# A change to a kernel

A Trainium2 kernel in raw Bass. Each change is traced through the code before it is run; then its result is given, and at the end why.

## The inputs

From the reference program:

~~~python
D_MODEL = 1024
BATCH = 1
SEQ = 256
DEPTH = 4
N_MIXERS = 3
FOX_HEADS = 16
FOX_HEAD_DIM = D_MODEL // FOX_HEADS
Q_BLOCK = 128
S5_GROUP = 16
S5_GROUPS = D_MODEL // S5_GROUP
S5_STATE = 64
SCAN_CHUNK = 128
POOL_WINDOWS = (2, 4, 8, 16)
POOL_GROUP = D_MODEL // len(POOL_WINDOWS)
D_FF = ((8 * D_MODEL + 3 * 256 - 1) // (3 * 256)) * 256
DN_ALPHA = (2.0 * DEPTH) ** 0.25
DN_BETA = (8.0 * DEPTH) ** -0.25
LN_EPS = 1e-5
N_FOX = (DEPTH + 2) // 3
N_S5 = (DEPTH + 1) // 3
N_POOL = DEPTH // 3
kernel_name = "fox_s5_pool_interleaved_deepnorm"
_drawn_inputs = setup_inputs
def setup_inputs(seed: int = 0) -> dict:
    key = jax.random.key(seed)
    ks = jax.random.split(key, 32)
    f32 = jnp.float32
    def nrm(k, shape, sc):
        return jax.random.normal(k, shape, f32) * sc
    d = D_MODEL
    a_im_base = math.pi * jnp.arange(S5_STATE, dtype=f32)
    return {
        "x": nrm(ks[0], (BATCH, SEQ, d), 1.0),
        "ln_g": 1.0 + nrm(ks[1], (DEPTH, 2, d), 0.02),
        "ln_b": nrm(ks[2], (DEPTH, 2, d), 0.02),
        "fox_w_qkv": nrm(ks[3], (N_FOX, d, 3 * d), d ** -0.5),
        "fox_w_f": nrm(ks[4], (N_FOX, d, FOX_HEADS), 0.1 * d ** -0.5),
        "fox_b_f": jax.random.uniform(ks[5], (N_FOX, FOX_HEADS), f32, 1.0, 6.0),
        "fox_w_o": nrm(ks[6], (N_FOX, d, d), DN_BETA * d ** -0.5),
        "s5_w_in": nrm(ks[7], (N_S5, d, d), d ** -0.5),
        "s5_a_re": -0.5 + nrm(ks[8], (N_S5, S5_GROUPS, S5_STATE), 0.01),
        "s5_a_im": a_im_base + nrm(ks[9], (N_S5, S5_GROUPS, S5_STATE), 0.01),
        "s5_log_dt": jax.random.uniform(ks[10], (N_S5, S5_GROUPS), f32, math.log(1e-3), math.log(1e-1)),
        "s5_b_re": nrm(ks[11], (N_S5, S5_GROUPS, S5_STATE, S5_GROUP), (2 * S5_GROUP) ** -0.5),
        "s5_b_im": nrm(ks[12], (N_S5, S5_GROUPS, S5_STATE, S5_GROUP), (2 * S5_GROUP) ** -0.5),
        "s5_c_re": nrm(ks[13], (N_S5, S5_GROUPS, S5_GROUP, S5_STATE), S5_STATE ** -0.5),
        "s5_c_im": nrm(ks[14], (N_S5, S5_GROUPS, S5_GROUP, S5_STATE), S5_STATE ** -0.5),
        "s5_d": nrm(ks[15], (N_S5, d), 1.0),
        "s5_w_glu": nrm(ks[16], (N_S5, d, 2 * d), DN_BETA * d ** -0.5),
        "s5_b_glu": nrm(ks[17], (N_S5, 2 * d), 0.02),
        "pool_w_in": nrm(ks[18], (N_POOL, d, d), d ** -0.5),
        "pool_w_grp": nrm(ks[19], (N_POOL, len(POOL_WINDOWS), POOL_GROUP, POOL_GROUP), POOL_GROUP ** -0.5),
        "pool_scale": 1.0 + nrm(ks[20], (N_POOL, d), 0.02),
        "pool_w_out": nrm(ks[21], (N_POOL, d, d), DN_BETA * d ** -0.5),
        "ffn_w1": nrm(ks[22], (DEPTH, d, D_FF), d ** -0.5),
        "ffn_w3": nrm(ks[23], (DEPTH, d, D_FF), d ** -0.5),
        "ffn_w2": nrm(ks[24], (DEPTH, D_FF, d), DN_BETA * D_FF ** -0.5),
    }
def setup_inputs(seed=0):
    import zlib
    import numpy as np
    out = dict(_drawn_inputs(seed))
    spreads = {}
    factors = {'fox_w_f': 37.087,
     's5_a_re': 64.0,
     's5_a_im': 64.0,
     's5_log_dt': 64.0,
     's5_b_re': 64.0,
     's5_b_im': 64.0,
     's5_c_re': 64.0,
     's5_c_im': 64.0,
     's5_b_glu': 28.294,
     'pool_scale': 76.324}
    for name, (base, spread) in spreads.items():
        noise = np.random.default_rng([zlib.crc32(name.encode()), seed]).standard_normal(out[name].shape)
        drawn = base * np.exp(spread * noise) if base else spread * noise
        out[name] = __import__('jax').numpy.asarray(drawn.astype(out[name].dtype))
    for name, factor in factors.items():
        out[name] = (out[name] * factor).astype(out[name].dtype)
    return out
~~~

## The kernel

This version passes the check below. Parts that the changes do not touch are left out, as marked.

~~~python
from contextlib import ExitStack
import numpy as np
import concourse.bass as bass
from concourse import mybir
F32 = mybir.dt.float32
F32R = mybir.dt.float32r
I32 = mybir.dt.int32
ALU = mybir.AluOpType
ACT = mybir.ActivationFunctionType
AX_X = mybir.AxisListType.X
P = 128
SEQ = 256
D = 1024
KC = D // P
TM = SEQ // P
HALF = 512
DEPTH = 4
D_FF = 2816
FCH = D_FF // P
HEADS, HD = 16, 64
# ... lines 21 to 25 left out
ALPHA = (2.0 * DEPTH) ** 0.25
LN_EPS = 1e-5
NEG = -1.0e30
RAW = 4
SPL = 4
# ... lines 31 to 36 stand in the diff
T_FFN = 3 * FCH
MIXERS = ("fox", "s5", "pool", "fox")
MIX_TILES = {"fox": T_FOX, "s5": T_S5, "pool": T_POOL}
# ... lines 40 to 47 left out
C_N = C_ID16 + GC
WIN_EDGE = SEQ
WIN_N = WIN_EDGE + P
# ... lines 51 to 55 left out
def constants():
# ... lines 57 to 67 left out
    for w, win in enumerate(WINDOWS):
        at = C_N + w * WIN_N
# ... lines 70 to 76 left out
def build(nc, t, layers=DEPTH, last_ffn=True):
    starts = []
    at = 0
    for l in range(layers):
        starts.append(at)
        at += MIX_TILES[MIXERS[l]] + T_FFN
    n_tiles = at
    n_ln = 2 * layers
    F0, S0 = starts[0] + T_FOX, starts[1]
# ... lines 86 to 91 stand in the diff
        place, before, held = [], [], {}
        for c in range(n_tiles):
            if c == QA_OUT:
                order = order[:2] + more[2:] + order[2:]
            if c == CT_LEFT:
                order = [p for p in order if p in first]
            if c == G0:
                order = first
            if c == CT_IN:
# ... lines 101 to 106 stand in the diff
            place.append(p)
            before.append(held.get(p))
            held[p] = c
        for c in (QA_OUT + 2, QA_OUT + 3, CT_IN, CT_IN + 1, CT_IN + 2, CT_IN + 3):
            before[c] = None
        return place, before
    place, before = ring()
    with ExitStack() as ctx:
        def sb(name, shape, dt=F32):
            return ctx.enter_context(nc.sbuf_tensor(name, shape, dt))
        def sem(name):
            return ctx.enter_context(nc.semaphore(name))
        def overlay(*specs):
            with ExitStack() as inner:
                return [inner.enter_context(nc.sbuf_tensor(n, s, d)) for n, s, d in specs]
        bank = [ctx.enter_context(nc.psum_tensor(f"bank{i}", [P, HALF], F32)) for i in range(8)]
# ... lines 123 to 137 left out
        raw = sb("raw", [P, RAW, D])
        whi = sb("whi", [P, SPL, D], F32R)
        wlo = sb("wlo", [P, SPL, D], F32R)
        x_tm = sb("x_tm", [P, TM, D])
        sb("before_x", [P, 112])
        with ExitStack() as inner:
            xboth = inner.enter_context(nc.sbuf_tensor("xboth", [P, KC, 2, SEQ], F32R))
        xhi, xlo = xboth[:, :, 0, :], xboth[:, :, 1, :]
# ... lines 146 to 149 left out
        silu = sb("silu", [P, SEQ])
        hval = sb("hval", [P, SEQ])
        with ExitStack() as inner:
            hhi = inner.enter_context(nc.sbuf_tensor("hhi", [P, 2, SEQ], F32R))
            hlo = inner.enter_context(nc.sbuf_tensor("hlo", [P, 2, SEQ], F32R))
        zg, = overlay(("zg", [HEADS, 4, SEQ], F32))
        sc_last, = overlay(("sc_last", [P, 2, 3 * P], F32))
        turn_sb = sb("turn_sb", [P, 2, HALF])
        _, h3hi, h3lo, h4hi, h4lo = overlay(("below_h3", [P, D], F32), ("h3hi", [P, SEQ], F32R), ("h3lo", [P, SEQ], F32R),
                                            ("h4hi", [P, SEQ], F32R), ("h4lo", [P, SEQ], F32R))
# ... lines 160 to 165 stand in the diff
                return h3hi[:, :], h3lo[:, :]
            if c == FCH - 1:
                return h4hi[:, :], h4lo[:, :]
            return hhi[:, c % 2, :], hlo[:, c % 2, :]
        ohi, olo = overlay(("ohi", [P, KC, SEQ], F32R), ("olo", [P, KC, SEQ], F32R))
        cosT, sinT = overlay(("cosT", [P, GROUPS, NBLK], F32), ("sinT", [P, GROUPS, NBLK], F32))
        sb("held", [P, 2 * KC * SEQ])
        ka, vt, sc, pT, ones, wf_hi, wf_lo = overlay(
            ("ka", [KQ, HEADS, SEQ], F32), ("vt", [P, TM, D], F32),
            ("sc", [P, 2, 3 * P], F32), ("pT", [P, 2, 3 * P], F32), ("ones", [HEADS, SEQ], F32),
            ("wf_hi", [P, KC, HEADS], F32R), ("wf_lo", [P, KC, HEADS], F32R))
        BT = sb("BT", [P, GROUPS, P])
        _, qa_first = overlay(("below_qa_first", [P, EXT * D], F32), ("qa_first", [KQ, HEADS, SEQ], F32))
# ... lines 179 to 183 left out
        one_row = xhi[:, 2, 0:P]
        dec = BT[:, 0:16, :].rearrange("p g n -> p (g n)")
        def ahead_at(l, step):
            return AHEAD if l > 0 else min(step // 3, 2) if step < PAIRS else min(2 + step - PAIRS, AHEAD)
        ext_hi, ext_lo = ext[:, :, 0, :], ext[:, :, 1, :]
# ... lines 189 to 204 stand in the diff
            return toepA[:, g, :] if g < GROUPS // 2 else BT[:, g - GROUPS // 4, :]
        def after_fox(n):
            return n >= 0 and n % 2 == 0 and MIXERS[n // 2] == "fox"
# ... lines 208 to 224 left out
        raw_landed = [sem(f"raw_landed{i}") for i in range(RAW)]
        w_hi, w_lo, w_used = sem("w_hi"), sem("w_lo"), sem("w_used")
        small_landed, cst_landed, prm_landed, id_landed = sem("small_landed"), sem("cst_landed"), sem("prm_landed"), sem("id_landed")
        qa0_rows = sem("qa0_rows")
        wfhi_sb, wflo_sb, gate_c, mag_ready = sem("wfhi_sb"), sem("wflo_sb"), sem("gate_c"), sem("mag_ready")
        later_landed, x_landed, bglu_landed = sem("later_landed"), [sem("x0_landed"), sem("x1_landed")], sem("bglu_landed")
        ones_set, bhi_sb, blo_sb = sem("ones_set"), sem("bhi_sb"), sem("blo_sb")
        acc_read = sem("acc_read")
        sub_done, zeros_set = sem("sub_done"), sem("zeros_set")
        var_ready, std_ready = sem("var_ready"), sem("std_ready")
        xn_ready = [sem("xn0_ready"), sem("xn1_ready")]
        up_ps, hT_ps = sem("up_ps"), sem("hT_ps")
        xnT_ready, xhi_ready, xT_ready = sem("xnT_ready"), sem("xhi_ready"), sem("xT_ready")
        gb_landed = sem("gb_landed")
# ... lines 239 to 244 stand in the diff
        v_sb, q_sb, k_sb = sem("v_sb"), sem("q_sb"), sem("k_sb")
        s_ps, s_sb, e_sb, p_sb = sem("s_ps"), sem("s_sb"), sem("e_sb"), sem("p_sb")
        pT_ps, pT_sb, o_ps, ohi_sb, olo_sb = sem("pT_ps"), sem("pT_sb"), sem("o_ps"), sem("ohi_sb"), sem("olo_sb")
        prm_act, prm_dve = sem("prm_act"), sem("prm_dve")
        lam_ready, zz_ready, bc_scaled, b0_copied, turns = sem("lam_ready"), sem("zz_ready"), sem("bc_scaled"), sem("b0_copied"), sem("turns")
        wb_ps, bt_sb, bt_made, m_ps, m_sb, m_d, m_st, zero_st, tables = (
            sem(n) for n in ("wb_ps", "bt_sb", "bt_made", "m_ps", "m_sb", "m_d", "m_st", "zero_st", "tables"))
        u_ps, ug0_sb, ug1_sb = sem("u_ps"), sem("ug0_sb"), sem("ug1_sb")
        tp_ld = [sem(f"tp_ld{j}") for j in range(4)]
        u0_sb, u1_sb, uT_ps, uT_sb = sem("u0_sb"), sem("u1_sb"), sem("uT_ps"), sem("uT_sb")
        u2_ld = [sem("u2_ld0"), sem("u2_ld1")]
        by_n_ps, by_n_sb, by_n_sw = sem("by_n_ps"), sem("by_n_sb"), sem("by_n_sw")
        st_ps, st_sb, sw_ps, rot_sb, g_sb, gw_ps, hs_sb = (sem(n) for n in ("st_ps", "st_sb", "sw_ps", "rot_sb", "g_sb", "gw_ps", "hs_sb"))
        y_ps, y_sb, yT_ps, yhi_sb, ylo_sb = (sem(n) for n in ("y_ps", "y_sb", "yT_ps", "yhi_sb", "ylo_sb"))
        glu_ps, sig_sb = sem("glu_ps"), sem("sig_sb")
# ... lines 260 to 301 left out
        def _(sp):
# ... lines 303 to 312 left out
            def toep_load(j):
                dst = toepA[:, 16 * j:16 * j + 16, :] if j < 2 else BT[:, 16 * (j - 1):16 * (j - 1) + 16, :]
                sp.dma_start(dst, t["toep"][:, j * 2 * D:(j + 1) * 2 * D].rearrange("p (g n) -> p g n", g=16)).then_inc(tp_ld[j], 16)
            def u_moves(h):
                sp.wait_ge(u1_sb, h + 1)
                for j in (2 * h, 2 * h + 1):
                    sp.dma_start(U2[32 * j + 16:32 * j + 32, :, :], u_tm[:, 1, 256 * j:256 * j + 256]).then_inc(u2_ld[h], 16)
            def toep_moves(T0):
                sp.wait_ge(m_st, 16 * 64)
                sp.wait_ge(w_used, T0 + KC)
                toep_load(0)
                toep_load(1)
                for j in (2, 3):
                    sp.wait_ge(by_n_ps, j)
                    toep_load(j)
                sp.wait_ge(by_n_ps, 4)
                for r in range(4):
# ... lines 330 to 340 stand in the diff
                    if MIXERS[l] == "pool" and at in range(MIX_TILES["pool"]):
# ... lines 342 to 351 stand in the diff
                    h, k = (c - T1) // 4, T1 + 2 * ((c - T1) % 4)
                    sp.dma_start(raw[:, c % RAW, :].rearrange("p (k d) -> p k d", k=2),
                                 t["w"][k:k + 2, :, h * HALF:(h + 1) * HALF].rearrange("k p d -> p k d")).then_inc(raw_landed[c % RAW], 16)
                else:
                    sp.dma_start(raw[:, c % RAW, :], t["w"][tile_at(c)]).then_inc(raw_landed[c % RAW], 16)
                if c == T1 + 4 + RAW:
                    u_moves(0)
                if c == T1 + KC + RAW - 1:
                    u_moves(1)
                    toep_moves(T1)
            sp.wait_ge(out_ready[1], 1)
            sp.dma_start(t["out"][P:SEQ, 0:HALF], x_tm[:, 1, 0:HALF]).then_inc(stored, 16)
        @block.gpsimd
        def _(pool):
            pool.wait_ge(cst_landed, 16)
            own = [0]
            def step(ins):
                own[0] += 1
                ins.then_inc(pool_own, 1)
                pool.wait_ge(pool_own, own[0])
            TT = nc.gpsimd.tensor_tensor
# ... lines 373 to 380 left out
            def s5_parameters():
# ... lines 382 to 414 left out
                step(TT(mag8[:, :], r(4), r(4), ALU.mult))
                nc.gpsimd.memset(r(31)[:, 0:1], 0.0).then_inc(lam_ready, 1)
            def s5_turns():
                pool.wait_ge(w_used, CT_LEFT)
# ... lines 419 to 421 left out
                step(TS(prm[:, 1, :], prm[:, 1, :], sgn, None, ALU.mult))
                nc.gpsimd.memset(cosT[:, :, 0:1], 1.0)
# ... lines 424 to 430 stand in the diff
                        bc = lambda v: v[:, gs].unsqueeze(2).to_broadcast([P, n_g, k])
                        e1, e2 = (slot[0][:, i * HALF:i * HALF + n_g * k].rearrange("p (g n) -> p g n", g=n_g) for i in range(2))
                        cmul(cosT[:, gs, k:2 * k], sinT[:, gs, k:2 * k], cosT[:, gs, 0:k], sinT[:, gs, 0:k], bc(a[0]), bc(a[1]), e1, e2)
                    if 2 * k < NBLK:
# ... lines 435 to 440 stand in the diff
                if kind == "fox":
                    if l > 0:
# ... lines 443 to 446 left out
                    if l == 0 and layers > 1:
                        s5_parameters()
                        step(nc.gpsimd.memset(slot[2][:, 0:D], 0.0))
                        for k in range(8):
                            pool.dma_start(t["toep"][:, k * D:(k + 1) * D], slot[2][:, 0:D]).then_inc(zero_st, 16)
                        pool.wait_ge(zero_st, 16 * 8)
                for k in range(2):
# ... lines 454 to 457 left out
                    if kind == "s5" and k == 1 and "pool" in MIXERS[:layers]:
# ... lines 459 to 461 left out
                    if n == 1 and layers > 1:
                        s5_turns()
                        for h in range(2):
                            pool.wait_ge(m_d, h + 1)
# ... lines 466 to 471 stand in the diff
            nxt = [0]
            own = [0]
            def step(ins):
                own[0] += 1
                ins.then_inc(act_own, 1)
                act.wait_ge(act_own, own[0])
            def hi(c):
                act.wait_ge(raw_landed[c % RAW], 16 * (c // RAW + 1))
                if before[c] is not None:
                    act.wait_ge(w_used, before[c] + 1)
                if c in (QA_OUT + 2, QA_OUT + 3):
                    act.wait_ge(s_ps, HEADS)
                if c == FAR:
# ... lines 485 to 491 stand in the diff
                    nxt[0] += 1
            def high(n, m, b):
                act.wait_ge(xnT_ready, nth(n, m, b))
                nc.scalar.activation(xhi[:, 2 * b:2 * b + 2, m * P:(m + 1) * P],
                                     xn_at(n, m, b).rearrange("p (k t) -> p k t", k=2), ACT.Copy).then_inc(xhi_ready, 1)
# ... lines 497 to 530 left out
            def ffn(l, n):
                T0 = starts[l] + MIX_TILES[MIXERS[l]]
                E0 = FCH * l
                L = AHEAD if l > 0 else 0
                top = T0 + T_FFN + (AHEAD - 1 if l > 0 else 1)
                def split_to(c):
                    hi_to(min(c, top))
                def silu_half(m):
                    nc.scalar.activation(silu[:, :].rearrange("p (c f) -> p c f", c=2),
                                         up_half(n, m)[:, :].rearrange("p (c a f) -> p c a f", c=2, a=2)[:, :, 0, :], ACT.Silu).then_inc(silu_ready, 1)
# ... lines 541 to 563 stand in the diff
                act.wait_ge(h_ready, E0 + 1)
                silu_half(1)
                h_half(0)
                split_to(T0 + 6)
                h_half(1)
                if s5_here:
                    act.wait_ge(bc_scaled, 1)
                    nc.scalar.copy(BTs[:, :, STEP - 1, :], BA).then_inc(b0_copied, 1)
# ... lines 572 to 798 left out
        def _(dve):
# ... lines 800 to 802 left out
            def step(ins):
                own[0] += 1
                ins.then_inc(dve_own, 1)
                dve.wait_ge(dve_own, own[0])
            def mark(ins):
                own[0] += 1
                ins.then_inc(dve_own, 1)
            def marked():
# ... lines 811 to 817 stand in the diff
                    nxt[0] += 1
            def residual(n, m, j, src):
                if n > 0:
                    dve.wait_ge(xn_ready[m], 2 * n)
                cols = slice(j * HALF, (j + 1) * HALF)
# ... lines 823 to 828 stand in the diff
                mark(V.bn_stats(stats[:, j, :], x_tm[:, m, j * HALF:(j + 1) * HALF]))
            def low(n, m, b):
                dve.wait_ge(xhi_ready, nth(n, m, b) if n >= 0 else opened(m, b))
                pair, cols = slice(2 * b, 2 * b + 2), slice(m * P, (m + 1) * P)
                V.tensor_tensor(xlo[:, pair, cols], xn_at(n, m, b).rearrange("p (k t) -> p k t", k=2),
                                xhi[:, pair, cols].bitcast(F32), ALU.subtract).then_inc(xT_ready, 1)
# ... lines 835 to 839 left out
            def ln(n, last_tile, ahead, glu=None, between=False):
# ... lines 841 to 854 left out
                def centred(m, j):
                    dve.wait_ge(var_ready, 2 * n + m + 1)
                    cols = slice(j * HALF, (j + 1) * HALF)
# ... lines 858 to 861 left out
                def shifted(m, j):
                    marked()
                    cols = slice(j * HALF, (j + 1) * HALF)
# ... lines 865 to 905 left out
            def ffn(l, n):
                T0 = starts[l] + MIX_TILES[MIXERS[l]]
                E0 = FCH * l
                L = AHEAD if l > 0 else 0
                top = T0 + T_FFN + (AHEAD - 1 if l > 0 else 1)
# ... lines 911 to 914 left out
                def split_to(c):
                    lo_to(min(c, top))
# ... lines 917 to 920 left out
                def gate_half(m):
                    dve.wait_ge(silu_ready, E0 + m + 1)
                    V.tensor_tensor(h_tm[m].rearrange("p (c f) -> p c f", c=2), up_half(n, m)[:, :].rearrange("p (c a f) -> p c a f", c=2, a=2)[:, :, 1, :],
                                    silu[:, :].rearrange("p (c f) -> p c f", c=2), ALU.mult).then_inc(h_ready, 1)
                def h_low(m):
                    dve.wait_ge(hhi_ready, E0 + m + 1)
                    cols = slice(m * P, (m + 1) * P)
# ... lines 928 to 941 stand in the diff
                    gate(c)
                    split_to(u + 4 + L)
                    if c < FCH - 1:
                        table_piece()
                    gate_lo(c)
# ... lines 947 to 956 stand in the diff
                h_low(0)
                scale(5)
                split_to(T0 + 6)
                h_low(1)
                scale(6)
                for c in range(2, FCH):
                    chunk(c)
# ... lines 964 to 1099 left out
            def s5_scale(part):
# ... lines 1101 to 1103 left out
                TT = V.tensor_tensor
# ... lines 1105 to 1129 left out
            def s5_tables(i):
# ... lines 1131 to 1138 left out
                TT = V.tensor_tensor
# ... lines 1140 to 1306 left out
        def _(pe):
            mm = nc.tensor.matmul
# ... lines 1309 to 1323 left out
            def fm(c, dst, bhi, blo, chunks=None, w_at=None, n=None):
                chunks = list(range(KC)) if chunks is None else chunks
                w_at = (lambda i: slice(i * P, (i + 1) * P)) if w_at is None else w_at
                if n is not None:
                    for b in range(KC // 2):
                        pe.wait_ge(xhi_ready, nth(n, 1, b))
                        for kc in (2 * b, 2 * b + 1):
                            mm(dst, hi_of(c)[:, w_at(kc)], bhi[:, kc, :], start=(kc == 0), stop=False)
                            mm(dst, lo_of(c)[:, w_at(kc)], bhi[:, kc, :], start=False, stop=False)
                        pe.wait_ge(xT_ready, nth(n, 1, b))
                        for kc in (2 * b, 2 * b + 1):
                            ins = mm(dst, hi_of(c)[:, w_at(kc)], blo[:, kc, :], start=False, stop=(kc == KC - 1))
                    return ins
                for i, kc in enumerate(chunks):
                    wh, wl = hi_of(c)[:, w_at(i)], lo_of(c)[:, w_at(i)]
                    mm(dst, wh, bhi[:, kc, :], start=(i == 0), stop=False)
                    mm(dst, wh, blo[:, kc, :], start=False, stop=False)
                    ins = mm(dst, wl, bhi[:, kc, :], start=False, stop=(i == len(chunks) - 1))
                return ins
            def tm_half(c, m, a_hi, a_lo, banks, first, last=False, lo_ready=None):
                cols = slice(m * P, (m + 1) * P)
# ... lines 1345 to 1353 left out
            def tm(c, a_hi, a_lo, banks, first, last, done=None):
                for m in range(TM):
                    ins = tm_half(c, m, a_hi, a_lo, banks, first, last)
                    if done is not None:
                        done(m, ins)
                return ins
# ... lines 1360 to 1378 left out
            def tm_end(n, acts, ready, banks=bank[0:4], swap=0, late=False):
                def product(i, b, lo_act, lo_w, stop=False):
                    c, a_hi, a_lo = acts[i]
                    cols, half = slice(b // 2 * P, (b // 2 + 1) * P), slice((b + swap) % 2 * HALF, ((b + swap) % 2 + 1) * HALF)
# ... lines 1383 to 1409 left out
            def used(ins):
                ins.then_inc(w_used, 1)
# ... lines 1412 to 1432 left out
            def four_tiles(T0, n, m):
# ... lines 1434 to 1442 left out
                def low(b):
# ... lines 1444 to 1461 left out
            def four_more(T0, m, out):
                w = (whi, wlo) if place[T0] == 0 else (ext_hi, ext_lo)
                out = out[:, :].rearrange("p (i f) -> p i f", i=4)
                cols = slice(m * P, (m + 1) * P)
# ... lines 1466 to 1471 left out
                pe.wait_ge(w_lo, T0 + 4)
# ... lines 1473 to 1475 left out
            def ffn(l, n):
                T0 = starts[l] + MIX_TILES[MIXERS[l]]
                E0 = FCH * l
                acc = bank[0:4]
                def h_turned(m):
                    pe.wait_ge(h_ready, E0 + m + 1)
                    for c in range(2):
# ... lines 1483 to 1503 stand in the diff
                    for i in range(2):
                        if b >= 1:
                            pe.wait_ge(bt_sb, 2 * b + i - 1)
# ... lines 1507 to 1509 left out
                s5_here = l == 0 and layers > 1
                pe.wait_ge(w_lo, T0 + 4)
                four_tiles(T0, n, 0).then_inc(up_ps, 1)
                four_tiles(T0, n, 1).then_inc(w_used, 4)
                h_turned(0)
# ... lines 1515 to 1526 stand in the diff
                    if s5_here and c == FCH - 2:
                        m_half(0)
                down(FCH - 4)
# ... lines 1530 to 1536 stand in the diff
                E1, E2 = PAIRS * f, HEADS * f
                def gate_logits():
                    pe.wait_ge(xT_ready, 8 * (n + 1) + 8 if n >= 0 else 8)
                    pe.wait_ge(wflo_sb, f + 1)
                    for kc in range(KC):
                        mm(bank[4][0:HEADS, 0:SEQ], wf_hi[:, kc, :], xhi[:, kc, :], start=(kc == 0), stop=False)
                        mm(bank[4][0:HEADS, 0:SEQ], wf_hi[:, kc, :], xlo[:, kc, :], start=False, stop=False)
                        ins = mm(bank[4][0:HEADS, 0:SEQ], wf_lo[:, kc, :], xhi[:, kc, :], start=False, stop=(kc == KC - 1))
                    ins.then_inc(gate_ps, 1)
                if n < 0:
                    used(tm_first(T0, bank[0:4]))
                    for c in range(1, KC):
                        pe.wait_ge(w_lo, T0 + c + 1)
# ... lines 1550 to 1571 left out
                acc = acc_banks("fox")
# ... lines 1573 to 1602 left out
                def outputs(p):
# ... lines 1604 to 1606 left out
                    for s in range(2):
                        h = 2 * p + s
                        pe.wait_ge(pT_sb, E2 + h + 1)
                        dst = slice(s * HD, (s + 1) * HD)
# ... lines 1611 to 1649 left out
            def s5(l, n):
                T0 = starts[l]
                def u_half(i, m, ready=False):
                    h, t = i // 4, T0 + i
                    dst, cols = bank[2 * h + m][:, :], slice(m * P, (m + 1) * P)
# ... lines 1655 to 1688 left out
                def states(j):
# ... lines 1690 to 1694 left out
                    for q in range(4):
                        at = j // 2 * HALF + q * P
# ... lines 1697 to 1814 left out
            def poolmix(l, n):
                T0 = starts[l]
                def pooled(p):
                    q, at = p // 2, (3 - p) * WIN_N
                    pe.wait_ge(uh_sb, 2 * q + 2)
                    for e in range(2):
                        cols = slice((2 * (p % 2) + e) * P, (2 * (p % 2) + e + 1) * P)
# ... lines 1822 to 1884 left out
def _pack(w):
    tiles = []
    def fm(a, c):
        tiles.append(a[:, c * P:(c + 1) * P].reshape(KC, P, P).transpose(1, 0, 2).reshape(P, D))
    def tm(a, kc):
        tiles.append(a[kc * P:(kc + 1) * P, :])
# ... lines 1891 to 1966 left out
~~~

## The check

Each version is built for the chip and then run in the instruction-level simulator with its race detector on. The run must end, and the outputs must be finite and agree with the reference within bounds. A version can fail by a data race, a semaphore race, a deadlock, NaN or inf, wrong values, a read of memory that it has not written, or a refusal by the build. The simulator fills memory that was never written with NaN and refuses most reads of bytes that still belong to an earlier tile.

## Change 1, to the kernel above

~~~diff
--- before.py
+++ after.py
@@ -31,6 +31,7 @@
 EXT = 4
 AHEAD = 4
 LAST = 3
+SEVEN = 8
 T_FOX = KC + 2 * PAIRS + KC
 T_S5 = KC + 2 * KC
 T_POOL = KC + 2 + KC
@@ -86,6 +87,18 @@
     G0, F1 = S0 + KC, S0 + T_S5
     QA_OUT, CT_LEFT, FAR, CT_IN = F0 - 4, F0 + 6, S0 + 1, F1 - 8
     SKIPS = (starts[2] - 40, starts[2] + 12, starts[3] + 12)
+    def up_at(l, c):
+        if l > 0 and c < FCH - 3:
+            return 2 * c if c < 2 else 6 * (c // 2) - 2 + 2 * (c % 2)
+        return 2 * c if c < 3 else 3 * c - 1 if c < FCH - 2 else 2 * c + FCH - 4
+    def down_at(l, c):
+        if l > 0 and c < 2 * SEVEN:
+            return 6 * (c // 2) + 8 + c % 2
+        if l > 0 and c < FCH - 4:
+            return 6 * SEVEN + 6 + c - 2 * SEVEN
+        return 6 + c if c < 2 else 3 * c + 4 if c < FCH - 4 else T_FFN - FCH + c
+    seven_of = {starts[l] + MIX_TILES[MIXERS[l]] + down_at(l, c): ((l - 1) * SEVEN + c // 2, c % 2)
+                for l in range(1, layers) for c in range(2 * SEVEN)}
     def ring():
         first, more = list(range(SPL)), list(range(SPL, SPL + EXT))
         order = first + more[:2]
@@ -101,6 +114,11 @@
                 order = more + order
             if c in SKIPS:
                 order = order[2:] + order[:2]
+            if c in seven_of:
+                pair, second = seven_of[c]
+                place.append(None)
+                before.append(c - 9 if pair % SEVEN == 0 else c - 5 - second)
+                continue
             p = SPL + EXT if c == FAR else order[0]
             if c != FAR:
                 order = order[1:] + [p]
@@ -160,6 +178,9 @@
         KQ = HD + HEADS
         _, qa_late = overlay(("below_qa_late", [P, 3 * 2 * D], F32), ("qa_late", [KQ, HEADS, SEQ], F32))
         _, far_hi, far_lo = overlay(("below_far", [P, 4 * 2 * D], F32), ("far_hi", [P, D], F32R), ("far_lo", [P, D], F32R))
+        _, hs_hi, hs_lo, hs, mix, sums, shi, slo = overlay(
+            ("below_seven", [P, 3 * 2 * D], F32), ("hs_hi", [P, 2, 8, P], F32R), ("hs_lo", [P, 2, 8, P], F32R), ("hs", [P, 8, P], F32),
+            ("mix", [P, 3, HALF], F32), ("sums", [P, 4, HALF], F32), ("shi", [P, 7, HALF], F32R), ("slo", [P, 7, HALF], F32R))
         slot = [sb(f"slot{i}", [P, 2 * D]) for i in range(5)]
         def h_buf(c):
             if c == FCH - 2:
@@ -189,16 +210,25 @@
         def qa_of(f):
             return (qa_first, qa_late)[f]
         h_tm = [slot[0][:, m * SEQ:(m + 1) * SEQ] for m in range(TM)]
+        def in_seven(c, w):
+            first = seven_of[c][1]
+            return w[:, first:2 * first + 1, :].rearrange("p a d -> p (a d)")
+        def width(c):
+            return HALF if c in seven_of and seven_of[c][1] == 0 else D
         def hi_of(c):
+            if c in seven_of:
+                return in_seven(c, shi)
             p = place[c]
             return whi[:, p, :] if p < SPL else ext_hi[:, p - SPL, :] if p < SPL + EXT else far_hi[:, :]
         def lo_of(c):
+            if c in seven_of:
+                return in_seven(c, slo)
             p = place[c]
             return wlo[:, p, :] if p < SPL else ext_lo[:, p - SPL, :] if p < SPL + EXT else far_lo[:, :]
-        def up_at(c):
-            return 2 * c if c < 3 else 3 * c - 1 if c < FCH - 2 else 2 * c + FCH - 4
-        def down_at(c):
-            return 6 + c if c < 2 else 3 * c + 4 if c < FCH - 4 else T_FFN - FCH + c
+        def h_count(l, c):
+            return c + 1 if l == 0 else FCH + (l - 1) * (FCH - 2 * SEVEN) + c - 2 * SEVEN + 1
+        def up_bank(l, i):
+            return bank[4 + i][:, 0:SEQ] if l == 0 else bank[4][:, i * SEQ:(i + 1) * SEQ]
         def acc_banks(kind):
             return [bank[4], bank[5], bank[2], bank[3]] if kind == "fox" else bank[0:4]
         def toep_of(g):
@@ -239,6 +269,9 @@
         silu_ready = sem("silu_ready")
         h_ready, hhi_ready, hlo_ready = sem("h_ready"), sem("hhi_ready"), sem("hlo_ready")
         dve_own, act_own, pool_own = sem("dve_own"), sem("act_own"), sem("pool_own")
+        sums_made, sum_hi, sum_lo = sem("sums_made"), sem("sum_hi"), sem("sum_lo")
+        hs_set, hs_hi_set, hs_lo_set = sem("hs_set"), sem("hs_hi_set"), sem("hs_lo_set")
+        m1_out, m_read = sem("m1_out"), sem("m_read")
         stored = sem("stored")
         out_ready = [sem("out0_ready"), sem("out1_ready")]
         gate_ps, gate_z, gate_l, ka_rows, qa_rows = sem("gate_ps"), sem("gate_z"), sem("gate_l"), sem("ka_rows"), sem("qa_rows")
@@ -330,11 +363,12 @@
                     at = r // 2 * D + r % 2 * HALF
                     sp.dma_start(bglu[32 * r:32 * r + 1, :], t["b_glu"][:, at:at + HALF]).then_inc(bglu_landed, 16)
             T1 = starts[1] if layers > 1 else n_tiles
-            ffn_order = [0] * T_FFN
-            for c in range(FCH):
-                ffn_order[up_at(c)] = max(3 * c - 1, 0)
-                ffn_order[up_at(c) + 1] = max(3 * c - 1, 0) + 1
-                ffn_order[down_at(c)] = min(3 * c + 4, T_FFN - 1)
+            ffn_order = [[0] * T_FFN for l in range(layers)]
+            for l in range(layers):
+                for c in range(FCH):
+                    ffn_order[l][up_at(l, c)] = max(3 * c - 1, 0)
+                    ffn_order[l][up_at(l, c) + 1] = max(3 * c - 1, 0) + 1
+                    ffn_order[l][down_at(l, c)] = min(3 * c + 4, T_FFN - 1)
             def tile_at(c):
                 for l in range(layers):
                     at = c - starts[l]
@@ -342,10 +376,12 @@
                         return starts[l] + (pool_order + [KC + 1, KC + 2 + 6, KC + 2 + 7, KC] + [KC + 2 + k for k in pool_order[2:]])[at]
                     at = c - starts[l] - MIX_TILES[MIXERS[l]]
                     if at in range(T_FFN):
-                        return c - at + ffn_order[at]
+                        return c - at + ffn_order[l][at]
                 return c
             for c in range(RAW, n_tiles):
                 sp.wait_ge(w_lo, c - RAW + 1)
+                if c - RAW in seven_of:
+                    sp.wait_ge(sums_made, 2 * seven_of[c - RAW][0] + 2)
                 for dst, src in LATER.get(c - KC - RAW, []):
                     sp.dma_start(dst, src).then_inc(later_landed, 16)
                 if T1 <= c < T1 + KC:
@@ -424,7 +460,7 @@
                 step(nc.gpsimd.memset(sinT[:, :, 0:1], 0.0))
                 for k in (1, 2, 4, 8, 16):
                     if 2 * k == NBLK:
-                        pool.wait_ge(w_used, F0 + up_at(FCH - 4))
+                        pool.wait_ge(w_used, F0 + up_at(0, FCH - 4))
                     n_g = min(GROUPS, HALF // k)
                     for g0 in range(0, GROUPS, n_g):
                         gs = slice(g0, g0 + n_g)
@@ -435,6 +471,19 @@
                         cmul(sq[0], sq[1], a[0], a[1], a[0], a[1], r(0), r(1))
                         a, sq = sq, a
                 nc.gpsimd.memset(slot[0][:, 0:1], 0.0).then_inc(turns, 1)
+            def weight_sums(l, p):
+                a = starts[l] + MIX_TILES[MIXERS[l]] + down_at(l, 2 * p)
+                i = (l - 1) * SEVEN + p
+                for c in (a, a + 1):
+                    pool.wait_ge(raw_landed[c % RAW], 16 * (c // RAW + 1))
+                b11, b12 = (raw[:, a % RAW, j * HALF:(j + 1) * HALF] for j in range(2))
+                b21, b22 = (raw[:, (a + 1) % RAW, j * HALF:(j + 1) * HALF] for j in range(2))
+                if i > 0:
+                    pool.wait_ge(sum_lo, 2 * i)
+                step(TT(sums[:, 0, :], b12, b11, ALU.subtract))
+                TT(sums[:, 1, :], b22, b12, ALU.subtract).then_inc(sums_made, 1)
+                step(TT(sums[:, 2, :], b22, sums[:, 0, :], ALU.subtract))
+                TT(sums[:, 3, :], sums[:, 2, :], b21, ALU.subtract).then_inc(sums_made, 1)
             n = 0
             for l in range(layers):
                 kind = MIXERS[l]
@@ -466,6 +515,9 @@
                             for s in range(STEP):
                                 for j in range(4):
                                     pool.dma_start(*toep_block(s, j, h)).then_inc(m_st, 16)
+                    if k == 1 and l > 0:
+                        for p in range(SEVEN):
+                            weight_sums(l, p)
                     n += 1
         @block.scalar
         def _(act):
@@ -485,7 +537,7 @@
                     act.wait_ge(tables, 1)
                 if CT_IN <= c < CT_IN + EXT:
                     act.wait_ge(y_ps, 4)
-                nc.scalar.activation(hi_of(c), raw[:, c % RAW, :], ACT.Copy).then_inc(w_hi, 1)
+                nc.scalar.activation(hi_of(c), raw[:, c % RAW, 0:width(c)], ACT.Copy).then_inc(w_hi, 1)
             def hi_to(c):
                 while nxt[0] <= min(c, n_tiles - 1):
                     hi(nxt[0])
@@ -541,23 +593,71 @@
                 def h_half(m):
                     act.wait_ge(hT_ps, TM * l + m + 1)
                     nc.scalar.activation(hhi[:, :, m * P:(m + 1) * P], bank[6 + m][:, 0:SEQ].rearrange("p (c t) -> p c t", c=2), ACT.Copy).then_inc(hhi_ready, 1)
-                def chunk(c):
-                    u = T0 + up_at(c)
-                    split_to(u + 3 + L)
-                    act.wait_ge(w_used, u + 1)
-                    nc.scalar.activation(silu[:, :], bank[4][:, 0:SEQ], ACT.Silu).then_inc(silu_ready, 1)
-                    split_to(u + 4 + L)
-                    if c == 2:
-                        act.wait_ge(w_used, T0 + down_at(0) + 1)
+                def silu_of(c):
+                    act.wait_ge(h_ready, E0 + c)
+                    act.wait_ge(w_used, T0 + up_at(l, c) + 1)
+                    nc.scalar.activation(silu[:, :], up_bank(l, 0), ACT.Silu).then_inc(silu_ready, 1)
+                def h_high(c):
+                    if l == 0 and c == 2:
+                        act.wait_ge(w_used, T0 + down_at(l, 0) + 1)
+                    if l > 0 and c == FCH - 4:
+                        act.wait_ge(w_used, T0 + down_at(l, c - 2) + 1)
                     act.wait_ge(h_ready, E0 + c + 1)
                     nc.scalar.activation(h_buf(c)[0], hval[:, :], ACT.Copy).then_inc(hhi_ready, 1)
+                def chunk(c):
+                    u = T0 + up_at(l, c)
+                    split_to(u + 3 + L)
+                    silu_of(c)
+                    split_to(u + 4 + L)
+                    h_high(c)
                     split_to(u + 5 + L)
+                def pair_high(p):
+                    i = (l - 1) * SEVEN + p
+                    act.wait_ge(hs_set, i + 1)
+                    nc.scalar.activation(hs_hi[:, p % 2, :, :].rearrange("p a t -> p (a t)"), hs[:, :, :].rearrange("p a t -> p (a t)"),
+                                         ACT.Copy).then_inc(hs_hi_set, 1)
+                def sums_high(p, h):
+                    act.wait_ge(sums_made, 2 * ((l - 1) * SEVEN + p) + h + 1)
+                    nc.scalar.activation(shi[:, 3 + 2 * h:5 + 2 * h, :].rearrange("p a d -> p (a d)"),
+                                         sums[:, 2 * h:2 * h + 2, :].rearrange("p a d -> p (a d)"), ACT.Copy).then_inc(sum_hi, 1)
+                def with_sevens():
+                    silu_half(0)
+                    split_to(T0 + 5)
+                    act.wait_ge(w_used, T0 + 4)
+                    act.wait_ge(h_ready, E0 + 1)
+                    silu_half(1)
+                    split_to(T0 + 7)
+                    pair_high(0)
+                    for p in range(SEVEN):
+                        at = T0 + up_at(l, 2 * p + 2)
+                        split_to(at + 5)
+                        sums_high(p, 0)
+                        silu_of(2 * p + 2)
+                        sums_high(p, 1)
+                        split_to(at + 7)
+                        if p == SEVEN - 1:
+                            h_high(2 * p + 2)
+                        silu_of(2 * p + 3)
+                        split_to(at + 8)
+                        if p == SEVEN - 1:
+                            h_high(2 * p + 3)
+                        else:
+                            pair_high(p + 1)
+                        split_to(at + 9)
+                    act.wait_ge(w_used, T0 + down_at(l, 2 * SEVEN - 1) + 1)
+                    nc.scalar.copy(mix[:, 0, :], bank[1][:, :]).then_inc(m1_out, 1)
+                    for c in range(2 * SEVEN + 2, FCH):
+                        chunk(c)
+                    split_to(top)
                 def bt_block(b):
                     for i in range(2):
                         act.wait_ge(wb_ps, 2 * b + i + 1)
                         nc.scalar.copy(BT[:, 8 * b + 4 * i:8 * b + 4 * i + 4, :], bank[6 + i][:, :].rearrange("p (g n) -> p g n", g=4)).then_inc(bt_sb, 1)
                 s5_here = l == 0 and layers > 1
                 act.wait_ge(up_ps, l + 1)
+                if l > 0:
+                    with_sevens()
+                    return
                 silu_half(0)
                 split_to(T0 + 5)
                 act.wait_ge(w_used, T0 + 4)
@@ -811,7 +911,7 @@
                 dve.wait_ge(dve_own, own[0])
             def lo(c):
                 dve.wait_ge(w_hi, c + 1)
-                V.tensor_tensor(lo_of(c), raw[:, c % RAW, :], hi_of(c).bitcast(F32), ALU.subtract).then_inc(w_lo, 1)
+                V.tensor_tensor(lo_of(c), raw[:, c % RAW, 0:width(c)], hi_of(c).bitcast(F32), ALU.subtract).then_inc(w_lo, 1)
             def lo_to(c):
                 while nxt[0] <= min(c, n_tiles - 1):
                     lo(nxt[0])
@@ -823,6 +923,9 @@
                 if n == 1 and m == 1 and layers > 1:
                     V.scalar_tensor_tensor(x_tm[:, m, cols], x_tm[:, m, cols], ALPHA, src, ALU.mult, ALU.add).then_inc(acc_read, 1)
                     dve.wait_ge(acc_read, j + 1)
+                    return
+                if n % 2 == 1 and n > 1:
+                    step(V.tensor_tensor(x_tm[:, m, cols], src, x_tm[:, m, cols], ALU.add))
                     return
                 step(V.scalar_tensor_tensor(x_tm[:, m, cols], x_tm[:, m, cols], ALPHA, src, ALU.mult, ALU.add))
             def measure(m, j):
@@ -928,14 +1031,94 @@
                     V.tensor_tensor(hlo[:, :, cols], bank[6 + m][:, 0:SEQ].rearrange("p (c t) -> p c t", c=2),
                                     hhi[:, :, cols].bitcast(F32), ALU.subtract).then_inc(hlo_ready, 1)
                 def gate(c):
+                    if l > 0 and c < 2 * SEVEN and c % 2 == 0:
+                        dve.wait_ge(hs_lo_set, (l - 1) * SEVEN + c // 2)
+                    if l > 0 and c > 2 * SEVEN:
+                        dve.wait_ge(hlo_ready, h_count(l, c - 1))
+                    dst = hs[:, 2 * (c % 2):2 * (c % 2) + 2, :].rearrange("p a t -> p (a t)") if l > 0 and c < 2 * SEVEN else hval[:, :]
                     dve.wait_ge(silu_ready, E0 + c + 1)
-                    dve.wait_ge(w_used, T0 + up_at(c) + 2)
-                    V.tensor_tensor(hval[:, :], bank[5][:, 0:SEQ], silu[:, :], ALU.mult).then_inc(h_ready, 1)
+                    dve.wait_ge(w_used, T0 + up_at(l, c) + 2)
+                    V.tensor_tensor(dst, up_bank(l, 1), silu[:, :], ALU.mult).then_inc(h_ready, 1)
                 def gate_lo(c):
-                    dve.wait_ge(hhi_ready, E0 + c + 1)
+                    dve.wait_ge(hhi_ready, h_count(l, c))
                     V.tensor_tensor(h_buf(c)[1], hval[:, :], h_buf(c)[0].bitcast(F32), ALU.subtract).then_inc(hlo_ready, 1)
+                def h_block(m):
+                    dve.wait_ge(hT_ps, TM * l + m + 1)
+                    mark(V.tensor_copy(hs[:, m:m + 3:2, :], bank[6 + m][:, 0:SEQ].rearrange("p (c t) -> p c t", c=2)))
+                def pair_sums(p):
+                    if p == 0:
+                        marked()
+                    else:
+                        dve.wait_ge(h_ready, E0 + 2 * p + 2)
+                    mark(V.tensor_tensor(hs[:, 4, :], hs[:, 1, :], hs[:, 3, :], ALU.add))
+                    mark(V.tensor_tensor(hs[:, 5, :], hs[:, 0, :], hs[:, 1, :], ALU.subtract))
+                    marked()
+                    step(V.tensor_tensor(hs[:, 6, :], hs[:, 4, :], hs[:, 0, :], ALU.subtract))
+                    V.tensor_tensor(hs[:, 7, :], hs[:, 2, :], hs[:, 6, :], ALU.subtract).then_inc(hs_set, 1)
+                def pair_low(p):
+                    dve.wait_ge(hs_hi_set, (l - 1) * SEVEN + p + 1)
+                    V.tensor_tensor(hs_lo[:, p % 2, :, :].rearrange("p a t -> p (a t)"), hs[:, :, :].rearrange("p a t -> p (a t)"),
+                                    hs_hi[:, p % 2, :, :].rearrange("p a t -> p (a t)").bitcast(F32), ALU.subtract).then_inc(hs_lo_set, 1)
+                def sums_low(p, h):
+                    dve.wait_ge(sum_hi, 2 * ((l - 1) * SEVEN + p) + h + 1)
+                    V.tensor_tensor(slo[:, 3 + 2 * h:5 + 2 * h, :].rearrange("p a d -> p (a d)"), sums[:, 2 * h:2 * h + 2, :].rearrange("p a d -> p (a d)"),
+                                    shi[:, 3 + 2 * h:5 + 2 * h, :].rearrange("p a d -> p (a d)").bitcast(F32), ALU.subtract).then_inc(sum_lo, 1)
+                def x_at(m, j):
+                    return x_tm[:, m, j * HALF:(j + 1) * HALF]
+                def first_sums():
+                    dve.wait_ge(w_used, T0 + down_at(l, 2 * SEVEN - 1) + 1)
+                    mark(V.scalar_tensor_tensor(x_at(0, 0), x_at(0, 0), ALPHA, bank[1][:, :], ALU.mult, ALU.add))
+                    dve.wait_ge(m1_out, l)
+                    mark(V.tensor_tensor(mix[:, 1, :], bank[2][:, :], mix[:, 0, :], ALU.add))
+                    marked()
+                    mark(V.tensor_tensor(x_at(0, 0), bank[0][:, :], x_at(0, 0), ALU.add))
+                    V.tensor_tensor(mix[:, 2, :], bank[3][:, :], mix[:, 1, :], ALU.add).then_inc(m_read, 1)
+                def other_sums():
+                    dve.wait_ge(m_read, l)
+                    mark(V.scalar_tensor_tensor(x_at(0, 1), x_at(0, 1), ALPHA, mix[:, 1, :], ALU.mult, ALU.add))
+                    for j in range(2):
+                        mark(V.scalar_tensor_tensor(x_at(1, j), x_at(1, j), ALPHA, mix[:, 2, :], ALU.mult, ALU.add))
+                    marked()
+                    mark(V.tensor_tensor(x_at(0, 1), bank[7][:, :], x_at(0, 1), ALU.add))
+                    mark(V.tensor_tensor(x_at(1, 0), x_at(1, 0), bank[6][:, :], ALU.subtract))
+                    mark(V.tensor_tensor(x_at(1, 1), bank[7][:, :], x_at(1, 1), ALU.add))
+                    marked()
+                    step(V.tensor_tensor(x_at(0, 1), bank[5][:, :], x_at(0, 1), ALU.add))
+                def with_sevens():
+                    gate_half(0)
+                    split_to(T0 + 5)
+                    gate_half(1)
+                    h_block(0)
+                    split_to(T0 + 6)
+                    h_block(1)
+                    pair_sums(0)
+                    split_to(T0 + 7)
+                    pair_low(0)
+                    for p in range(SEVEN):
+                        at = T0 + up_at(l, 2 * p + 2)
+                        split_to(at + 5)
+                        sums_low(p, 0)
+                        sums_low(p, 1)
+                        gate(2 * p + 2)
+                        split_to(at + 7)
+                        if p == SEVEN - 1:
+                            gate_lo(2 * p + 2)
+                        split_to(at + 8)
+                        gate(2 * p + 3)
+                        if p < SEVEN - 1:
+                            pair_sums(p + 1)
+                            pair_low(p + 1)
+                        else:
+                            gate_lo(2 * p + 3)
+                        split_to(at + 9)
+                    first_sums()
+                    for c in range(2 * SEVEN + 2, FCH):
+                        chunk(c)
+                        if c == 2 * SEVEN + 2:
+                            other_sums()
+                    split_to(top)
                 def chunk(c):
-                    u = T0 + up_at(c)
+                    u = T0 + up_at(l, c)
                     split_to(u + 3 + L)
                     if c < FCH - 1:
                         table_piece()
@@ -947,10 +1130,13 @@
                     split_to(u + 5 + L)
                     if c < FCH - 1:
                         table_piece()
-                    dve.wait_ge(hlo_ready, E0 + c + 1)
+                    dve.wait_ge(hlo_ready, h_count(l, c))
                 def scale(part):
                     if tables_here:
                         s5_scale(part)
+                if l > 0:
+                    with_sevens()
+                    return
                 gate_half(0)
                 split_to(T0 + 5)
                 gate_half(1)
@@ -1483,21 +1669,32 @@
                         ins = nc.tensor.transpose(bank[6 + m][:, c * P:(c + 1) * P], h_tm[m][:, c * P:(c + 1) * P], ident)
                     ins.then_inc(hT_ps, 1)
                 def up1(c):
-                    u = T0 + up_at(c)
+                    u = T0 + up_at(l, c)
                     pe.wait_ge(w_lo, u + 1)
                     if c > 2:
                         pe.wait_ge(silu_ready, E0 + c)
-                    used(fm(u, bank[4][:, 0:SEQ], xhi, xlo))
+                    used(fm(u, up_bank(l, 0), xhi, xlo))
                 def up3(c):
-                    u = T0 + up_at(c) + 1
+                    u = T0 + up_at(l, c) + 1
                     pe.wait_ge(w_lo, u + 1)
                     pe.wait_ge(h_ready, E0 + c)
-                    used(fm(u, bank[5][:, 0:SEQ], xhi, xlo))
+                    used(fm(u, up_bank(l, 1), xhi, xlo))
                 def down(c):
-                    t = T0 + down_at(c)
+                    t = T0 + down_at(l, c)
                     pe.wait_ge(w_lo, t + 1)
-                    pe.wait_ge(hlo_ready, E0 + (2 if c < 2 else c + 1))
-                    used(tm(t, hhi[:, c % 2, :], hlo[:, c % 2, :], acc, c == 0, False))
+                    pe.wait_ge(hlo_ready, 2 if l == 0 and c < 2 else h_count(l, c))
+                    used(tm(t, hhi[:, c % 2, :], hlo[:, c % 2, :], acc, c == (2 * SEVEN if l > 0 else 0), False))
+                def seven(p):
+                    t, i = T0 + down_at(l, 2 * p), (l - 1) * SEVEN + p
+                    pe.wait_ge(w_lo, t + 2)
+                    pe.wait_ge(hs_lo_set, i + 1)
+                    pe.wait_ge(sum_lo, 2 * i + 2)
+                    for a, w, b in ((0, 0, 1), (2, 1, 0), (7, 2, 5), (3, 6, 6), (4, 3, 7), (6, 5, 2), (5, 4, 3)):
+                        mm(bank[b][:, :], hs_hi[:, p % 2, a, :], shi[:, w, :], start=p == 0, stop=False)
+                        low = mm(bank[b][:, :], hs_hi[:, p % 2, a, :], slo[:, w, :], start=False, stop=False)
+                        last = mm(bank[b][:, :], hs_lo[:, p % 2, a, :], shi[:, w, :], start=False, stop=p == SEVEN - 1)
+                    used(low)
+                    used(last)
                 def bt_block(b):
                     pe.wait_ge(bt_made, b + 1)
                     pe.wait_ge(b0_copied, 1)
@@ -1515,12 +1712,19 @@
                 up1(2)
                 h_turned(1)
                 up3(2)
-                down(0)
-                down(1)
+                if l == 0:
+                    down(0)
+                    down(1)
                 for c in range(3, FCH):
                     up1(c)
                     up3(c)
-                    if c < FCH - 3:
+                    if l > 0 and c % 2 == 1 and c <= 2 * SEVEN + 1:
+                        seven(c // 2 - 1)
+                    if l > 0 and c == 2 * SEVEN + 2:
+                        pe.wait_ge(m_read, l)
+                        down(c - 2)
+                        down(c - 1)
+                    if l == 0 and c < FCH - 3:
                         down(c - 1)
                     if s5_here and 5 <= c < 13:
                         bt_block(c - 5)
@@ -1530,7 +1734,7 @@
                 t, h = T0 + T_FFN - 3, FCH - 3
                 def ready(i):
                     pe.wait_ge(w_lo, t + i + 1)
-                    pe.wait_ge(hlo_ready, E0 + h + i + 1)
+                    pe.wait_ge(hlo_ready, h_count(l, h + i))
                 tm_end(n + 1, [(t + i,) + h_buf(h + i) for i in range(3)], ready)
             def fox(l, f, n):
                 T0 = starts[l]
~~~

### Trace

1. Hunks, in order.
- `SEVEN = 8`.
- `up_at(l, c)`, `down_at(l, c)`: new FFN tile order for l > 0; `seven_of` maps 16 down tiles per layer to (pair, second).
- `ring()`: seven tiles get place `None` and `before` of c-9 or c-5-second.
- New overlay: `below_seven`, `hs_hi`, `hs_lo`, `hs`, `mix`, `sums`, `shi`, `slo`.
- `in_seven`, `width`, `h_count`, `up_bank` (both halves in `bank[4]` for l > 0).
- Eight new semaphores.
- SP: `ffn_order` per layer; wait on `sums_made` before reloading a seven slot of `raw`.
- Pool: `weight_sums` reads `raw`, writes `sums`.
- ACT: `hi` width, `silu_of`, `h_high`, `pair_high`, `sums_high`, `with_sevens`, copy of `bank[1]` to `mix`.
- DVE: `lo` width, `residual` without `ALPHA` for odd n > 1, `gate`, `h_block`, `pair_*`, `sums_low`, `first_sums`, `other_sums`.
- PE: `seven` into banks 0-3 and 5-7, changed `down`, `ready`.

2. Tile order for l > 0, offsets from T0, FCH = 22, T_FFN = 66. Up tiles: 0-3, then c=2,3 at 4-7, c=4,5 at 10-13, c=16,17 at 46-49, c=18 at 52,53, c=19..21 at 56-61. Down tiles: pair p at 6p+8, 6p+9, up to 50,51; c=16,17 at 54,55; c=18..21 at 62-65. Every offset 0..65 appears once, and PE consumes them in that order, so `w_used` still counts tiles.

3. Space and names. The overlay per partition: 24576 + 8192 + 8192 + 4096 + 6144 + 8192 + 14336 + 14336 = 88064 bytes. `far_lo` ends at 40960, so the overlay covers the five `slot` tiles (40960) and 47104 bytes beyond. The later allocations are left out, so no total can be formed. `h_tm` is `slot[0]` at 0-2048, inside `below_seven`. `qa_late` begins at 24576 like `hs_hi`; the fox lines that order it are left out. Each new name has its writer: `hs` 0-3 by `h_block` or `gate`, 4-7 by `pair_sums`; `shi` 0 (width 512), 1-2, 3-6 by `hi` and `sums_high`.

4. Algebra. `hs` 0..3 are A11, A21, A12, A22; 4 = S1, 5 = S3, 6 = S2, 7 = S4. `sums` are T1, T3, T2 and T2-B21. Bank 1 = A11·B11, 0 = A12·B21, 5 = S4·B22, 6 = A22·T4, 7 = S1·T1, 2 = S2·T2, 3 = S3·T3. C11 = b1+b0, C12 = b1+b2+b7+b5, C21 = b1+b2+b3-b6, C22 = b1+b2+b3+b7. `first_sums` and `other_sums` add exactly these, applying `ALPHA` once, which matches the plain add in `residual`. No DVE instruction takes two PSUM inputs.

5. Pool neighbours. `step` increments and awaits `pool_own`. `sums[:, 2]` reads `sums[:, 0]` after a step; `sums[:, 3]` reads `sums[:, 2]` after a step. Can pair i overwrite `sums` early? `pool.wait_ge(sum_lo, 2 * i)` covers both DVE reads, which themselves follow `sum_hi`. SP reloads slot a%4 only after `sums_made` reaches 2·pair+2, both increments from Pool. Closed.

6. `shi` reuse. For p ≥ 1, a = 6p+8: `before[a]` = 6p+3, `before[a+1]` = 6p+3, so `hi` waits `w_used` ≥ T0+6p+4, which is `used(last)` of `seven(p-1)`. In ACT's loop `split_to(at + 5)` reaches 6p+9, already issued by the previous trip's `split_to(at + 9)` (6(p-1)+13 = 6p+7 only), so `hi(6p+8)` and `hi(6p+9)` fall in trip p, ahead of `sums_high(p, ·)`; that wait also protects `shi` 3-6. `pair_high(p+1)` rewrites `hs_hi[(p+1)%2]`, last read by `seven(p-1)`, behind the same wait. For p = 0, `before` = T0-1 or T0, waiting `w_used` ≥ T0 or T0+1.

7. Cycle check, trip p. ACT `hi(6p+8)` needs `seven(p-1)`, whose inputs all come from trip p-1 or earlier. `sums_high(p,0)` needs Pool, needing `raw_landed` for 6p+8, 6p+9, needing `w_lo` 6p+6 from DVE's earlier `split_to` calls. ACT `split_to(at + 7)` reaches 6p+11... tile 6p+12 uses slot of 6p+8, needing `sums_made` 2i+2, independent of PE's work in trip p. Ring places for up tiles: with four places, tile 6p+10 follows 6p+4, 6p+11 follows 6p+5, 6p+12 follows 6p+6, 6p+13 follows 6p+7. `hi(6p+11)` needs `up3(2p+2)`, needing `h_ready` of c=2p+1, earlier. `hi(6p+13)` needs `up3(2p+3)`, needing `gate(2p+2)`, earlier. No cycle under this assumption; the ring order itself is left out.

8. `bank[4]` shared by both halves. ACT reads columns 0-255 after `w_used` ≥ u+1, the end of `up1(c)`. PE then runs `up3(c)`: `pe.wait_ge(w_lo, u + 1)` and `pe.wait_ge(h_ready, E0 + c)`, then writes columns 256-511 of the same bank. `h_ready` ≥ E0+c is `gate(c-1)`, not `silu_of(c)`. For l=1, c=2: `up1(2)` raises `w_used` to T0+5; ACT issues `silu_of(2)` reading `bank[4][:, 0:256]`; PE runs `h_turned(1)` then `up3(2)` once `h_ready` ≥ 24, already met. Does `w_lo` ≥ T0+6 order it? `hi(T0+5)` is issued before `silu_of(2)`, so it does not. Nothing orders the ACT read against the PE write, on all 128 partitions of one bank.

9. Likewise `up1(c+1)` waits only its tile's `w_lo` and `silu_ready` ≥ E0+c+1, then writes columns 0-255 with `start=True` while DVE's `gate(c)` reads columns 256-511; `gate(c)` itself is released by that same `silu_ready` value. For c=2: `up1(3)` and `gate(2)` run together. The Trainium skill, PSUM — Partial Sum Buffer, states that a TensorE write and a ScalarE or VectorE read in one bank and quadrant collide even on disjoint columns, with wrong data and an error. Before the change the halves sat in banks 4 and 5. The bytes are disjoint and the accumulation groups are sequential, so the fault is the bank conflict alone, and it recurs for every c from 2 to 21 in layers 1 to 3.

10. End of the sevens. DVE reads `bank[1]` after `w_used` ≥ T0+52, and ACT's `nc.scalar.copy(mix[:, 0, :], bank[1][:, :])` waits on the same value. `dve.wait_ge(m1_out, l)` comes after the DVE read. Two engines read one bank unordered; the same page counts read against read as a collision. `down(16)` waits `m_read`, which closes banks 0-3 against the restart.

11. `h_count`. Layer 0 gives 22 increments of `hhi_ready`; layer 1 gives six (c=16..21), and `h_count(1,16)` = 23, `h_count(2,16)` = 29. Consistent. `h_high(18)` rewrites `hhi[:, 0]` after `w_used` ≥ T0+55, `down(16)`. `h_high(19)` rewrites `hhi[:, 1]` after `silu_of(19)` waited on tile 56, past `down(17)`. `gate(c)` overwriting `hs` waits `hs_lo_set`. `other_sums` reads banks 5-7; whether the tail writes them is left out.

12. Weighing. Tile order, counts, algebra and the reuse of `sums`, `shi`, `hs_hi` and `hs` close on the printed lines. The build could refuse for space, but that sum cannot be formed. The unordered accesses to `bank[4]` in steps 8 and 9 hold on every schedule, first at layer 1, c=2, and the `bank[1]` pair of step 10 follows. The forecast is a data race in the form of a PSUM bank conflict.

Verdict before the run: it fails with a data race (chance of passing: 25 in 100).

### Result

The version failed with a data race.

~~~text
PsumBankConflict: PSUM bank conflict (core 0): Activation READ(bank4) and the earlier PE WRITE(bank4) both use PSUM bank 4, partitions 0-31, and nothing orders them: the earlier instruction is PE instruction #3020 and engine Activation is only synchronized with PE instructions through #2996.
Prior Instruction I-9972 :  PE Matmult out=[dt.float32@bank4_set+256:[[512, 128], [1, 256]]] in=[dt.float32r@xboth_set+3584:[[4096, 128], [1, 256]], dt.float32r@wlo_set+1920:[[4096, 128], [1, 128]]] start_tensor_calc=False stop_tensor_calc=True tile_size=(128, 128) tile_position=(0, 0)  update:S[w_used]++1
Current Instruction I-2294 : ACT Activation wait:S[w_used]>=127 out=[dt.float32@silu_set:[[256, 128], [1, 256]]] in=[dt.float32@bank4_set:[[512, 128], [1, 256]], 0, 1, 0] func=ActivationFunctionType.Silu  update:S[silu_ready]++1
~~~

## Trying a fix

Step 8 found this fault: the wait `w_used` >= 127 is `silu_of(2)` in layer 1, and PE #3020, place 1 of `wlo`, ends `up3(2)` in bank 4. `up3` needs the `silu_ready` count of its own chunk. Steps 9 and 10 name the sister pairs, mended too.

~~~diff
--- before.py
+++ after.py
@@ -1068,6 +1068,6 @@
                 def first_sums():
                     dve.wait_ge(w_used, T0 + down_at(l, 2 * SEVEN - 1) + 1)
+                    dve.wait_ge(m1_out, l)
                     mark(V.scalar_tensor_tensor(x_at(0, 0), x_at(0, 0), ALPHA, bank[1][:, :], ALU.mult, ALU.add))
-                    dve.wait_ge(m1_out, l)
                     mark(V.tensor_tensor(mix[:, 1, :], bank[2][:, :], mix[:, 0, :], ALU.add))
                     marked()
@@ -1674,4 +1674,6 @@
                     if c > 2:
                         pe.wait_ge(silu_ready, E0 + c)
+                    if l > 0 and c > 2:
+                        pe.wait_ge(h_ready, E0 + c)
                     used(fm(u, up_bank(l, 0), xhi, xlo))
                 def up3(c):
@@ -1679,4 +1681,6 @@
                     pe.wait_ge(w_lo, u + 1)
                     pe.wait_ge(h_ready, E0 + c)
+                    if l > 0:
+                        pe.wait_ge(silu_ready, E0 + c + 1)
                     used(fm(u, up_bank(l, 1), xhi, xlo))
                 def down(c):
~~~

Bank 4 now goes `up1(c)`, `silu_of(c)`, `up3(c)`, `gate(c)`, `up1(c+1)`, and DVE reads bank 1 after ACT's copy. `silu_of(c)` never needs `up3(c)`, and `gate(c)` never needs `up1(c+1)`, so no cycle appears on the printed lines. No memory is added. The risk is a later fault the first one hid, likely in reuse of the overlaid bytes or in left-out waits. Chance of passing: 66 in 100.

The patched version passed the check.

The run confirms that the three edits together pass; none was tested alone, and the patched version was not run on a chip. It cures the fault. In layers 1 to 3 it gives up the overlap of `up3(c)` with `silu_of(c)`, of `up1(c+1)` with `gate(c)`, and of the two `bank[1]` reads, which sharing those banks requires. In `up1` the `silu_ready` wait is now implied there. No further place to mend shows in the printed lines.

## Why change 1 failed

The rule comes from the Trainium skill, PSUM — Partial Sum Buffer: two engines may not use one bank and quadrant at once, even on disjoint columns. Before the change the two up products lay in banks 4 and 5, so `h_ready` in `up3` guarded bank 5 and `silu_ready` in `up1` guarded bank 4. A chip would be harmed: by that page an overlap raises `PSUM_COLLISION` and the reader mostly gets wrong data (not run).

The trace in hindsight. Step 8 decided it. Step 9's pair is real: `up1(c+1)` exists for c up to 20, so at c = 21 only step 8's pair is left. Neither step 9's pair nor step 10's was reported by a run; the patched version orders both.

Step 6's "already issued by the previous trip's" is false: that trip reaches 6p+7, as the same sentence then says. Step 7's four ring places are false, and so is its "the ring order itself is left out": `ring()` is printed whole, and `order = more + order` at `CT_IN` = F1 − 8 gives eight places from there on.

Step 3's "The later allocations are left out" is false in part: `sb("held", [P, 2 * KC * SEQ])` and `BT` are printed after the `slot` tiles, and the overlay reaches over both; only others are left out. The space doubt of step 3 is settled, since the build accepted the overlay. Step 3's `qa_late` overlap and step 11's tail rested on left-out lines; the patched version passed with both unchanged.

To carry over. When a change packs two matmul outputs into column halves of one PSUM bank to free another bank, check every ScalarE or VectorE access to one half against the TensorE write of the other half, and those two engines' accesses against each other, because waits that sufficed for separate banks may not order them.
